# Forward pass of SSD, latent-attention and retention blocks with memory attention

A Trainium2 kernel in Tile, and a series of changes to it. Each change is traced through the code, then its result is given.

The kernel streams weight tiles from HBM into three `raw` buffers, splits each into a high and a low float32r part on ScalarE and VectorE, and multiplies them against feature tiles that are held split in the same way, accumulating in two `psg` tiles. `run_stream` walks the list of subs; ahead of each matmul it loads and splits later subs, waits in `drive` until the feature tiles are marked `done`, and after it calls `step_tasks`. Everything else (norms, convolutions, attention heads, gating) is written as Python generators that advance from `yield` to `yield` beside the stream and pass values through dictionaries such as `L0` and `L1`. Activations live in the `unit` and `half` pools, each with one tag and a fixed number of slots; short results pass through four `psb` banks counted by `free_banks`. The scheduler derives the semaphores from the order in which the code writes and reads each tile.

## The inputs

The reference program's inputs, by name, type and shape:

~~~text
x: float32 [1, 256, 2048]
mem: float32 [1, 256, 2048]
positions: int32 [1, 256]
mem_norm_w: float32 [2048]
norm0_w: float32 [2048]
w_in0: float32 [2048, 10272]
sc_conv_w: float32 [3, 1024]
ssd_conv_w: float32 [4, 3072]
ssd_conv_b: float32 [3072]
ssd_dt_bias: float32 [32]
ssd_a_log: float32 [32]
ssd_d: float32 [32]
ssd_norm_w: float32 [2048]
mem_k0: float32 [2048, 512]
mem_v0: float32 [2048, 512]
w_out0: float32 [3584, 2048]
norm1_w: float32 [2048]
w_in1: float32 [2048, 4416]
mla_q_norm_w: float32 [768]
mla_kv_norm_w: float32 [512]
mla_w_uq: float32 [768, 3072]
mla_w_ukv: float32 [512, 4096]
mem_k1: float32 [2048, 512]
mem_v1: float32 [2048, 512]
w_out1: float32 [2560, 2048]
final_norm_w: float32 [2048]
norm1_2: float32 [1, 2048]
norm2_2: float32 [1, 2048]
final_norm_2: float32 [2048]
ret_w_in_2: float32 [1, 2048, 12288]
ret_gn_gain_2: float32 [1, 8, 512]
ret_w_out_2: float32 [1, 4096, 2048]
gdn_w_in_2: float32 [0, 2048, 8224]
gdn_conv_w_2: float32 [0, 4, 6144]
gdn_a_log_2: float32 [0, 16]
gdn_dt_bias_2: float32 [0, 16]
gdn_norm_gain_2: float32 [0, 128]
gdn_w_out_2: float32 [0, 2048, 2048]
gla_w_in_2: float32 [0, 2048, 6160]
gla_w_gate_up_2: float32 [0, 16, 1024]
gla_gate_bias_2: float32 [0, 1024]
gla_norm_gain_2: float32 [0, 4, 512]
gla_w_out_2: float32 [0, 2048, 2048]
lru_w_in_2: float32 [0, 2048, 4096]
lru_conv_w_2: float32 [0, 4, 2048]
lru_conv_b_2: float32 [0, 2048]
lru_w_rgate_2: float32 [0, 16, 128, 128]
lru_b_rgate_2: float32 [0, 16, 128]
lru_w_igate_2: float32 [0, 16, 128, 128]
lru_b_igate_2: float32 [0, 16, 128]
lru_lambda_2: float32 [0, 2048]
lru_w_out_2: float32 [0, 2048, 2048]
mlp_w_up_2: float32 [1, 2048, 8192]
mlp_w_down_2: float32 [1, 8192, 2048]
~~~

## The kernel

This version passes the check below. Parts that the changes do not touch are left out, as marked.

~~~python
import numpy as np
import concourse.bass as bass
import concourse.tile as tile
from concourse import mybir
from concourse._compat import with_exitstack
F32 = mybir.dt.float32
F32R = mybir.dt.float32r
I32 = mybir.dt.int32
AF = mybir.ActivationFunctionType
ALU = mybir.AluOpType
AX = mybir.AxisListType
PSUM = bass.MemoryType.PSUM
D = 2048
T = 256
EPS = 1e-6
N_UNIT = 28
N_HALF = 15
N_SPLIT = 4
AHEAD = 2
MLP_PARTS = (6, 5, 5)
def rows(n, k0=0):
    return [(k0 + k, min(4, n - k)) for k in range(0, n, 4)]
def make_plan():
    plan = []
    def put(key, w, groups, c0, n=512, cols=None):
        plan.append((key, w, groups, np.arange(c0, c0 + n) if cols is None else cols))
    def put_a(key, w, c0, which=(0, 1)):
        for i in which:
            put(key + (i,), w, [(0, 8), (8, 8)], c0 + i * 256, 256)
    k16 = rows(16)
    put(("mv", 0), "mem_v0", [(0, 1), (1, 1), (2, 2)] + rows(12, 4), 0)
    put_a(("mk", 0), "mem_k0", 0)
    put(("mv", 1), "mem_v1", k16, 0)
    put_a(("mk", 1), "mem_k1", 0)
    for i in range(3):
        put(("dtm", i), "w_in0", k16, 9216 + i * 352, 352)
    put_a(("B",), "w_in0", 8192)
    put_a(("C",), "w_in0", 8704)
    for g in range(4):
        put_a(("xs", g), "w_in0", 6144 + g * 512)
        put_a(("sz", g), "w_in0", 4096 + g * 512)
    for j in range(2):
        for what, c0 in (("c", 1024), ("v", 2048), ("z", 3072), ("b", 0)):
            put_a(("sc", what, j), "w_in0", c0 + j * 512)
    for cb in range(4):
        put(("out0", cb), "w_out0", rows(4, 24) + rows(16, 8) + rows(8), cb * 512)
    for j in range(2):
        put(("cq", j), "w_in1", k16, j * 384, 384)
    for j in range(2):
        put(("ck", j), "w_in1", k16, 768 + j * 288, 288)
    put_a(("mq",), "w_in1", 3392)
    put_a(("mz",), "w_in1", 3904)
    r = np.arange(128)
    for pr in range(8):
        b = pr * 384
        put(("uq", pr), "mla_w_uq", rows(6), 0,
            cols=np.concatenate([b + r, b + 192 + r, b + 128 + r[:64], b + 320 + r[:64]]))
        b = pr * 512
        put(("ukv", pr), "mla_w_ukv", rows(4), 0,
            cols=np.concatenate([b + r, b + 256 + r, b + 128 + r, b + 384 + r]))
        put_a(("zc", pr // 2), "w_in1", 1344 + pr // 2 * 512, (pr % 2,))
    for cb in range(4):
        put(("out1", cb), "w_out1", [(16, 4)] + rows(16), cb * 512)
    def ret_pair(pr):
        put_a(("q", pr), "ret_w_in_2", pr * 512)
        put_a(("k", pr), "ret_w_in_2", 2048 + pr * 512)
        for h in (2 * pr, 2 * pr + 1):
            put(("v", h), "ret_w_in_2", k16, 4096 + h * 512)
            put(("g", h), "ret_w_in_2", k16, 8192 + h * 512)
# ... lines 70 to 78 left out
    for i, n in enumerate(MLP_PARTS):
        for j in range(j0, j0 + n):
            put_a(("up", j), "mlp_w_up_2", j * 512)
        for cb in range(4):
            put(("down", i, cb), "mlp_w_down_2", rows(4 * n, 4 * j0), cb * 512)
        j0 += n
    return plan
PLAN = make_plan()
VECS = [("mem_norm_w", 16), ("norm0_w", 16), ("norm1_w", 16), ("final_norm_w", 16), ("norm1_2", 16),
        ("norm2_2", 16), ("ssd_norm_w", 16), ("mla_q_norm_w", 6), ("mla_kv_norm_w", 4),
        ("sc_conv_w", 24), ("ssd_conv_w", 96), ("ssd_conv_b", 24), ("ret_gn_gain_2", 32)]
NVEC = sum(n for _, n in VECS)
# ... lines 91 to 96 left out
def block_kernel(ctx, tc, a, out):
    nc = tc.nc
    wraw = ctx.enter_context(tc.tile_pool(name="wraw", bufs=3))
    wsp = ctx.enter_context(tc.tile_pool(name="wsp", bufs=N_SPLIT))
    cst = ctx.enter_context(tc.tile_pool(name="cst", bufs=1))
    unit = ctx.enter_context(tc.tile_pool(name="unit", bufs=N_UNIT))
    half = ctx.enter_context(tc.tile_pool(name="half", bufs=N_HALF))
    tiny = ctx.enter_context(tc.tile_pool(name="tiny", bufs=24))
    psg = ctx.enter_context(tc.tile_pool(name="psg", bufs=2, space=PSUM))
    psb = ctx.enter_context(tc.tile_pool(name="psb", bufs=4, space=PSUM))
    serial = [0]
    free_banks = [4]
    def nm(s):
        serial[0] += 1
        return f"{s}_{serial[0]}"
    def U(shape, dt=F32, name="u"):
        return unit.tile(shape, dt, tag="u", name=nm(name))
    def H(shape, dt=F32, name="h"):
        return half.tile(shape, dt, tag="h", name=nm(name))
    def S(shape, name="s"):
        return tiny.tile(shape, F32, tag="t", name=nm(name))
    def C(shape, name, dt=F32):
        return cst.tile(shape, dt, name=name)
    def bank(shape, name):
        while free_banks[0] == 0:
            yield
        free_banks[0] -= 1
        return psb.tile(shape, F32, tag="b", name=nm(name))
    def rel():
        free_banks[0] += 1
    def wait(n):
        for _ in range(n):
            yield
    def tt(o, x, y, op):
        nc.vector.tensor_tensor(o, x, y, op)
# ... lines 132 to 136 left out
    def stt(o, x, s, y, o1, o2):
        nc.vector.scalar_tensor_tensor(o, x, s, y, o1, o2)
    def act(o, x, f, **kw):
        nc.scalar.activation(o, x, f, **kw)
    def mm(o, l, r, start, stop=True):
        nc.tensor.matmul(o, l, r, start=start, stop=stop, skip_group_check=True)
    def flat(ap):
        n = "abcd"[:ap.ndim - 1]
        return ap.rearrange(f"p {' '.join(n)} -> p ({' '.join(n)})")
    def split_to(hi, lo, x):
        nc.scalar.copy(hi, x)
        tt(lo, x, hi.bitcast(F32), ALU.subtract)
# ... lines 149 to 167 left out
    def col(name, i):
        return pv[:, voff[name] + i:voff[name] + i + 1]
# ... lines 170 to 178 left out
    class Feat:
# ... lines 180 to 183 left out
        def alloc(self, u, nk=4):
            for k in range(0, nk, 2):
                self.t[u * 2 + k // 2] = U([128, 2, 2, 256], F32R, self.name)
        def hi(self, kt, n=1):
            t = self.t[kt // 2]
            return t[:, kt % 2, 0, :] if n == 1 else t[:, :, 0, :]
        def lo(self, kt, n=1):
            t = self.t[kt // 2]
            return t[:, kt % 2, 1, :] if n == 1 else t[:, :, 1, :]
        def both(self, kt):
            return self.t[kt // 2][:, kt % 2, :, :].rearrange("p a c -> p (a c)")
        def mark(self, u, k0=0, n=4):
            self.done.update(u * 4 + k for k in range(k0, k0 + n))
        def write(self, kt, src, n=1):
# ... lines 198 to 204 left out
        def f(ps):
            return [("A", ps[:, i, :], (i * 128, (i + 1) * 128), i, 0) for i in range(nf)]
# ... lines 207 to 211 left out
        def f(ps):
            return [("B", ps[:, t, 0:ncols], (0, ncols), t, t) for t in range(2)]
# ... lines 214 to 218 left out
    def merged(post):
        def make(key, i):
            def f(ps):
                low = H([128, 2, 256], F32, "low")
                nc.scalar.copy(low, ps[:, :, 256:512])
                yield
                if key not in halves:
                    halves[key] = [U([128, 4, 256], F32, "blk"), 0]
                u = halves[key][0]
                tt(u[:, 2 * i:2 * i + 2, :], ps[:, :, 0:256], low, ALU.add)
                halves[key][1] += 1
                if halves[key][1] == 2:
                    halves.pop(key)
                    yield
                    yield from post(u)
            return f
        return make
    def add_job(entry, x, layout, post):
# ... lines 237 to 240 left out
        job.first = len(subs)
        for gi, (k0, nk) in enumerate(groups):
            off = woff.get(w, 0)
            n = 128 * nk * job.ncols
# ... lines 245 to 247 left out
            for s0 in range(0, nk, step):
                s = Job()
                s.job, s.gi, s.k0, s.nk, s.s0, s.src = job, gi, k0, nk, s0, src
                s.n = min(step, nk - s0)
                s.first = gi == 0 and s0 == 0
                s.last = gi == len(groups) - 1 and s0 + s.n >= nk
                subs.append(s)
        by_key[key] = job
    def emit_dma(m):
        s = subs[m]
        if m in pre_dma:
            pre_dma[m]()
        if s.s0 == 0:
            raw = wraw.tile([128, 2048], F32, tag="raw", name=nm("raw"))
            v = raw[:, 0:s.nk * s.job.ncols]
            (nc.scalar if m == 3 else nc.sync).dma_start(v, s.src)
            raws[(s.job.key, s.gi)] = v.rearrange("p (k c) -> p k c", c=s.job.ncols)
    def emit_split(m):
        s = subs[m]
        n, nc_ = s.n, s.job.ncols
        src = raws[(s.job.key, s.gi)][:, s.s0:s.s0 + n, :]
        hi = wsp.tile([128, 1024], F32R, tag="hi", name=nm("hi"))
        lo = wsp.tile([128, 1024], F32R, tag="lo", name=nm("lo"))
        hv_ = hi[:, 0:n * nc_].rearrange("p (k c) -> p k c", c=nc_)
        lv_ = lo[:, 0:n * nc_].rearrange("p (k c) -> p k c", c=nc_)
        split_to(hv_, lv_, src)
        splits[m] = (hv_, lv_)
    def emit_mm(m, only=None):
        s = subs[m]
        job = s.job
        if s.first and job.ps is None:
            job.ps = psg.tile([128, 2, 512], F32, tag="g", name=nm("g"))
        hv_, lv_ = splits[m]
        for k in range(s.n):
            kt = s.k0 + s.s0 + k
            xh, xl, xb = job.x.hi(kt), job.x.lo(kt), job.x.both(kt)
            for kind, dst, (c0, c1), bk, t in job.layout(job.ps):
                if only is not None and t != only:
                    continue
                wh, wl = hv_[:, k, c0:c1], lv_[:, k, c0:c1]
                if kind == "A":
                    trio = ((dst, wh, xb), (dst[:, 0:256], wl, xh))
                elif kind == "A3":
                    trio = ((dst, wh, xh), (dst, wh, xl), (dst, wl, xh))
                else:
                    sh, sl = xh[:, t * 128:t * 128 + 128], xl[:, t * 128:t * 128 + 128]
                    trio = ((dst, sh, wh), (dst, sh, wl), (dst, sl, wh))
                for d, l, r in trio:
                    mm(d, l, r, start=bk not in job.started, stop=False)
                    job.started.add(bk)
    def spawn(gen):
        tasks.append(gen)
    def step_tasks():
        for g in list(tasks):
# ... lines 302 to 305 left out
    def run_stream():
        n = len(subs)
        at = {"dma": 0, "split": 0}
        def dma_to(limit):
            while at["dma"] < n and at["dma"] <= limit:
                emit_dma(at["dma"])
                at["dma"] += 1
        def drive(cond):
            guard = 0
# ... lines 315 to 318 left out
        for m, s in enumerate(subs):
            if s.first and s.job.key in hooks:
                hooks[s.job.key]()
            while at["split"] < n and at["split"] <= m + (min(AHEAD, m) if m < n - 4 else 3):
                dma_to(at["split"])
                emit_split(at["split"])
                at["split"] += 1
            dma_to(min(at["split"] + 3, m + 3))
            drive(lambda: all(k in s.job.x.done for k in range(s.k0 + s.s0, s.k0 + s.s0 + s.n)))
            if m < n - 2:
                emit_mm(m)
                del splits[m]
                if s.last:
                    spawn(s.job.post(s.job.ps))
                step_tasks()
        for t in range(2):
            for m in (n - 2, n - 1):
                emit_mm(m, only=t)
            final_rows(subs[-1].job.ps, t)
        drive(lambda: not tasks)
    def evac_tr(feat, u, kp, ps, wcol):
        feat.write_scaled(u * 4 + kp, 2, lambda k: ps[:, k, :], lambda k: wcol(kp + k))
        feat.mark(u, kp, 2)
    def tr_block(src, feat, u, wcol, nk=4):
        feat.alloc(u, nk)
        held = []
        for kp in range(0, nk, 2):
            ps = yield from bank([128, 2, 256], "tr")
            for i in range(2):
                for t in range(2):
                    nc.tensor.transpose(ps[:, i, t * 128:(t + 1) * 128], src(t, kp + i), ident)
            held.append((kp, ps))
        yield
        for kp, ps in held:
            evac_tr(feat, u, kp, ps, wcol)
            rel()
    def tr_plain(dst, src):
        held = []
        for hp in range(2):
            ps = yield from bank([128, 2, 256], "trp")
            for i in range(2):
                for t in range(2):
                    h = hp * 2 + i
                    nc.tensor.transpose(ps[:, i, t * 128:(t + 1) * 128], src[:, t, h * 128:(h + 1) * 128], ident)
            held.append(ps)
        yield
        for hp in range(2):
            nc.scalar.copy(dst[:, hp * 2:hp * 2 + 2, :], held[hp])
            rel()
    def ssq(dst, src):
        junk = H(list(src.shape), F32, "junk")
        act(junk, src, AF.Square, accum_out=dst)
    def rstd_from(dst, sums, n, ncols):
        v = S([128, ncols])
        ts(v, sums, 1.0 / n, EPS, ALU.mult, ALU.add)
        nc.gpsimd.tensor_tensor(dst, v, mhalf[:, 0:ncols], ALU.pow)
    def token_stats(idx, cb, u):
        for t in range(2):
            ssq(part[:, idx, t, cb:cb + 1], u[:, t, :])
    def finish_stats(idx, slot, n, ncb=4):
        sm = S([128, 2])
        nc.vector.tensor_reduce(sm, part[:, idx, :, 0:ncb], AX.X, ALU.add)
        rstd_from(stat[:, slot, :], sm, n, 2)
    def bcast_rows(dst, rstd):
        ps = yield from bank([128, 256], "bc")
        for t in range(2):
            mm(ps[:, t * 128:(t + 1) * 128], rstd[:, t:t + 1].to_broadcast([128, 128]), ident, start=(t == 0))
        yield
        nc.scalar.copy(dst, ps)
        rel()
    def feat_rstd(dst, sqs, n):
        acc = sqs[0]
        for s in sqs[1:]:
            nc.gpsimd.tensor_tensor(acc, acc, s, ALU.add)
            yield
        nc.gpsimd.tensor_tensor(acc[:, 0:2, :], acc[:, 0:2, :], acc[:, 2:4, :], ALU.add)
        nc.gpsimd.tensor_tensor(acc[:, 0, :], acc[:, 0, :], acc[:, 1, :], ALU.add)
        yield
        yield
        ps = yield from bank([128, 2, 128], "fs")
        for t in range(2):
            mm(ps[:, t, :], acc[:, 0, t * 128:(t + 1) * 128], ones, start=(t == 0))
        yield
        rstd_from(dst, ps[:, :, 0], n, 2)
        rel()
        yield
    def three(dst, l, r, started, last=False):
        for i, (x, y) in enumerate(((l[0], r[0]), (l[0], r[1]), (l[1], r[0]))):
            mm(dst, x, y, start=(i == 0 and not started), stop=(last and i == 2))
    def parts(src, name):
        w = H([128, 2, 256], F32R, name)
        dst = [w[:, i, :] if src.ndim == 2 else w[:, i, :].rearrange("p (k c) -> p k c", c=128) for i in range(2)]
        nc.scalar.copy(dst[0], src)
        yield
        tt(dst[1], src, dst[0].bitcast(F32), ALU.subtract)
        return w[:, 0, :], w[:, 1, :]
    def mem_head(h, q, kT, v, mzs, feat, u, cnt):
        qp = yield from parts(q[:, h, :], "mqp")
        kp = yield from parts(kT[:, h, :], "mkp")
        yield
        ps = yield from bank([128, 2, 256], "ma.s")
        for t in range(2):
            three(ps[:, t, :], [x[:, t * 128:(t + 1) * 128] for x in qp], kp, t > 0, True)
        yield
        sc = 128 ** -0.5
        mx, nmx, sm, ri = S([128, 2]), S([128, 2]), S([128, 2]), S([128, 2])
        nc.vector.tensor_reduce(mx, ps, AX.X, ALU.max)
        ts(nmx, mx, -sc, None, ALU.mult)
        yield
        p = H([128, 2, 256], F32, "p")
        for t in range(2):
            act(p[:, t, :], ps[:, t, :], AF.Exp, bias=nmx[:, t:t + 1], scale=sc, accum_out=sm[:, t:t + 1])
        rel()
        yield
        nc.vector.reciprocal(ri, sm)
        for t in range(2):
            ts(p[:, t, :], p[:, t, :], ri[:, t:t + 1], None, ALU.mult)
        yield
        ps2 = yield from bank([128, 2, 256], "ma.t")
        for k in range(2):
            for t in range(2):
                nc.tensor.transpose(ps2[:, k, t * 128:(t + 1) * 128], p[:, t, k * 128:(k + 1) * 128], ident)
        yield
        ph, pl = H([128, 2, 256], F32R, "ph"), H([128, 2, 256], F32R, "pl")
        nc.scalar.copy(ph, ps2)
        yield
        tt(pl, ps2, ph.bitcast(F32), ALU.subtract)
        rel()
        vp = yield from parts(v[:, :, h * 128:(h + 1) * 128], "mvp")
        yield
        ps3 = yield from bank([128, 256], "ma.o")
        for k in range(2):
            three(ps3, [x[:, k * 128:(k + 1) * 128] for x in vp], (ph[:, k, :], pl[:, k, :]), k > 0, k == 1)
        yield
        y = p[:, 0, :]
        tt(y, ps3, mzs[:, h, :], ALU.mult)
        rel()
        yield
        feat.write(u * 4 + h, y)
        feat.mark(u, h, 1)
        cnt.append(h)
    def mem_attention(qT, kT, v, mzs, feat, u):
        feat.alloc(u)
        cnt = []
        for h in range(4):
            spawn(mem_head(h, qT, kT, v, mzs, feat, u, cnt))
            yield from wait(7)
        while len(cnt) < 4:
            yield
    xres = {}
    memt, h0, y0, h1 = Feat("mem"), Feat("h0"), Feat("y0"), Feat("h1")
    cqT, ckT, y1, h2 = Feat("cq"), Feat("ck"), Feat("y1"), Feat("h2")
    yr, h3, hid = Feat("yr"), Feat("h3"), Feat("hid")
    memu, kv, L0, L1, RT = {}, {}, {}, {}, {}
    def load_t(src, u, name):
        t = U([128, 4, 256], F32, name)
        nc.sync.dma_start(flat(t), src[u])
        return t
    def start():
        nc.scalar.dma_start(pv, a["c_vec"])
        memu[0] = U([128, 4, 256], F32, "mem")
        def load_mem(u, lo, hi, eng=nc.sync):
            if u not in memu:
                memu[u] = U([128, 4, 256], F32, "mem")
            eng.dma_start(flat(memu[u])[:, lo:hi], a["mem"][u][:, lo:hi])
        pre_dma[0] = lambda: load_mem(0, 0, 256)
        pre_dma[1] = lambda: load_mem(0, 256, 512)
        pre_dma[2] = lambda: load_mem(0, 512, 1024)
        for u in range(1, 4):
            pre_dma[2 * u + 1] = lambda u=u: load_mem(u, 0, 1024, nc.scalar)
        nc.vector.memset(ones, 1.0)
        nc.gpsimd.memset(mhalf, -0.5)
        spawn(prep_mem())
        spawn(setup())
        spawn(prep_x())
    def setup():
        yield
        nc.scalar.dma_start(flat(sq), a["c_sq"][:, 0:384])
        trs = H([128, 128], F32, "trs")
        nc.scalar.dma_start(trs, a["c_sq"][:, 384:512])
        nc.scalar.dma_start(invf, a["c_inv"])
        for i, n in enumerate(("ssd_dt_bias", "ssd_a_log", "ssd_d")):
            nc.scalar.dma_start(hv[:, i, :], a[n].partition_broadcast(128))
        yield from wait(4)
        nc.vector.tensor_copy(trs_r, trs)
        dv = hv[:, 2, :].rearrange("p (f two) -> p f two", two=2)
        nc.gpsimd.tensor_copy(dcol[0:64, :], dv[0:64, :, 0])
        nc.gpsimd.tensor_copy(dcol[64:128, :], dv[64:128, :, 1])
        o1, o2 = voff["final_norm_w"], voff["norm1_2"]
        nc.gpsimd.tensor_tensor(cw, pv[:, o1:o1 + 16], pv[:, o2:o2 + 16], ALU.mult)
    def prep_mem():
        sqs = []
        for u in range(4):
            memt.alloc(u)
            for kp, nk in ((0, 1), (1, 1), (2, 2)) if u == 0 else ((0, 2), (2, 2)):
                memt.write_scaled(u * 4 + kp, nk, lambda k: memu[u][:, kp + k, :],
                                  lambda k: col("mem_norm_w", u * 4 + kp + k))
                memt.mark(u, kp, nk)
                yield
            s = U([128, 4, 256], F32, "msq")
            act(s, memu.pop(u), AF.Square)
            sqs.append(s)
        yield from feat_rstd(stat[:, RM, :], sqs, D)
        rbm = H([128, 256], F32, "rbm")
        yield from bcast_rows(rbm, stat[:, RM, :])
        L0["rbm"] = rbm
    def prep_x():
        yield from wait(4)
        xu, sqs = [], []
        for u in range(4):
            xu.append(load_t(a["xt"], u, "xt"))
            yield from wait(2)
            s = U([128, 4, 256], F32, "xsq")
            act(s, xu[u], AF.Square)
            sqs.append(s)
        r0 = S([128, 2])
        yield from feat_rstd(r0, sqs, D)
        rb0 = H([128, 256], F32, "rb0")
        yield from bcast_rows(rb0, r0)
        yield
        for u in range(4):
            tt(xu[u], xu[u], rb0.unsqueeze(1).to_broadcast([128, 4, 256]), ALU.mult)
            yield
            h0.alloc(u)
            for kp in (0, 2):
                h0.write_scaled(u * 4 + kp, 2, lambda k: xu[u][:, kp + k, :],
                                lambda k: col("norm0_w", u * 4 + kp + k))
                yield
            h0.mark(u)
    def post_mv(i):
        def f(ps):
            u = U([128, 2, 512], F32, "v")
            nc.scalar.copy(u, ps)
            while "rbm" not in L0:
                yield
            for t in range(2):
                ts(u[:, t, :], u[:, t, :], stat[:, RM, t:t + 1], None, ALU.mult)
            kv["v", i] = u
            yield
        return f
    def post_mk(i):
        def f(ps):
            while "rbm" not in L0:
                yield
            kT = U([128, 4, 256], F32, "kT")
            tt(kT, ps, L0["rbm"].unsqueeze(1).to_broadcast([128, 4, 256]), ALU.mult)
            kv["k", i] = kT
            yield
        return f
    def rope_tables():
        tab = U([128, 3, 256], F32, "tab")
        L1["tab"] = tab
        posi = H([128, 256], I32, "posi")
        nc.sync.dma_start(posi, a["positions"][0].partition_broadcast(128))
        yield from wait(4)
        ang, kf, kh, r = (H([128, 256], F32, "rt") for _ in range(4))
        nc.vector.tensor_copy(ang, posi)
        ts(ang, ang, invf[:, 0:1], None, ALU.mult)
        yield
        big = float(1.5 * 2 ** 23)
        ts(kf, ang, float(np.float32(1.0 / (2 * np.pi))), None, ALU.mult)
        ts(kf, kf, big, None, ALU.add)
        ts(kf, kf, big, None, ALU.subtract)
        yield
        bigh = float(1.5 * 2 ** 35)
# ... lines 584 to 614 left out
        def f(ps):
            if i == 0:
                L0["mq"] = U([128, 2, 512], F32, "mq")
                L0["mz"] = U([128, 2, 512], F32, "mz")
                raw = H([128, 2, 32], F32, "dtr")
                nc.vector.tensor_copy(raw, ps[:, :, 0:32])
                nc.scalar.copy(L0["mq"][:, :, 0:320], ps[:, :, 32:352])
                spawn(dt_task(raw))
                yield
            elif i == 1:
                nc.scalar.copy(L0["mq"][:, :, 320:512], ps[:, :, 0:192])
                act(L0["mz"][:, :, 0:160], ps[:, :, 192:352], AF.Silu)
                yield
                L0["qT"] = U([128, 4, 256], F32, "qT")
                yield from tr_plain(L0["qT"], L0.pop("mq"))
            else:
                act(L0["mz"][:, :, 160:512], ps[:, :, 0:352], AF.Silu)
                yield
                zT = U([128, 4, 256], F32, "zT")
                yield from tr_plain(zT, L0.pop("mz"))
                yield
                yield from mem_attention(L0.pop("qT"), kv.pop(("k", 0)), kv.pop(("v", 0)), zT, y0, 6)
        return f
    def dt_task(raw):
# ... lines 639 to 645 left out
        yield
        ts(w, u, 1.0, None, ALU.add)
        yield
        act(m, w, AF.Ln)
        yield
        ts(w, w, -1.0, None, ALU.add)
        ts(d, w, 0.0, None, ALU.is_equal)
        tt(w, w, d, ALU.add)
        nc.vector.reciprocal(w, w)
        yield
        tt(w, w, m, ALU.mult)
        tt(w, w, d, ALU.add)
        tt(w, w, u, ALU.mult)
        stt(dts, z, 0.0, w, ALU.max, ALU.add)
        yield
        for t in range(2):
# ... lines 662 to 664 left out
        ps = yield from bank([128, 32], "sfx")
        mm(ps, trs_r.bitcast(F32), da[:, 0, :], start=True)
        yield
        act(sfx, ps, AF.Exp)
        rel()
    def conv(src, dst, wname, bname, nw, K, f0):
        for f in range(4):
            full = col(wname, (K - 1) * nw + f0 + f)
            act(dst[:, f, :], src[:, f, :], AF.Identity, scale=full,
                bias=0.0 if bname is None else col(bname, f0 + f))
        yield
        for f in range(4):
            for s in range(1, K):
                stt(dst[:, f, s:], src[:, f, 0:256 - s], col(wname, (K - 1 - s) * nw + f0 + f), dst[:, f, s:],
                    ALU.mult, ALU.add)
            if f % 2:
                yield
    def post_conv(key, f0):
        def f(ps):
            u = U([128, 4, 256], F32, "xbc")
            yield from conv(ps, u, "ssd_conv_w", "ssd_conv_b", 24, 4, f0)
            act(u, u, AF.Silu)
            L0[key] = u
        return f
    def post_sz(g):
        def f(ps):
            act(ps, ps, AF.Silu)
            L0["sz", g] = ps
            yield
            yield from ssd_group(g)
        return f
    def ssd_seg(g, hh, t, cb, segs):
        b = g * 8 + hh * 4
        rs = []
        for src in (dah, dal):
            r = H([128, 4, 128], F32R, "rhs")
            nc.gpsimd.tensor_tensor(
                r, tri.unsqueeze(1).to_broadcast([128, 4, 128]),
                src.bitcast(F32)[:, t, b:b + 4].unsqueeze(2).to_broadcast([128, 4, 128]), ALU.mult)
            rs.append(r)
            yield
        ps = yield from bank([128, 512], "seg")
        for i, r in enumerate(rs):
            mm(ps, trs_r, flat(r), start=(i == 0), stop=(i == 1))
        yield
        e = H([128, 4, 128], F32, "e")
        act(flat(e), ps, AF.Exp)
        rel()
        yield
        tt(e, e, cb[:, 0 if t == 0 else 2, :].unsqueeze(1).to_broadcast([128, 4, 128]), ALU.mult)
        segs[hh, t] = e
    def ssd_group(g):
# ... lines 717 to 804 left out
        def f(u):
            if what == "c":
                L0["c"] = u
            elif what == "v":
                tt(u, u, L0.pop("c"), ALU.mult)
                yield
                cv = U([128, 4, 256], F32, "scv")
                yield from conv(u, cv, "sc_conv_w", None, 8, 3, j * 4)
                L0["cv"] = cv
            elif what == "z":
                act(u, u, AF.Silu)
                yield
                cv = L0.pop("cv")
                tt(cv, cv, u, ALU.mult)
                L0["cz"] = cv
            else:
                cz = L0.pop("cz")
                tt(cz, u, cz, ALU.mult)
                yield
                y0.alloc(j)
                for fp in (0, 2):
                    y0.write(j * 4 + fp, cz[:, fp:fp + 2, :], 2)
                y0.mark(j)
            yield
        return f
    def post_res(cb, idx, feat, wcol, fin):
        def f(ps):
            x = xres[cb]
            for t in range(2):
                tt(x[:, t, :], x[:, t, :], ps[:, t, :], ALU.add)
            yield
            yield from tr_block(lambda t, k: x[:, t, k * 128:(k + 1) * 128], feat, cb, wcol)
            token_stats(idx, cb, x)
            if cb == 3:
                yield
                fin()
# ... lines 841 to 856 left out
        def f(ps):
            while "r1" not in L1:
                yield
            if j == 0:
                for t in range(2):
                    L1["cq", t] = U([128, 768], F32, "cq")
            for t in range(2):
                act(L1["cq", t][:, j * 384:(j + 1) * 384], ps[:, t, 0:384], AF.Copy, scale=stat[:, R1, t:t + 1])
            for t in range(2):
                ssq(part[:, 3, t, j:j + 1], L1["cq", t][:, j * 384:(j + 1) * 384])
            yield
            if j == 1:
                finish_stats(3, RQ, 768, 2)
                yield
                for t in range(2):
                    ts(L1["cq", t], L1["cq", t], stat[:, RQ, t:t + 1], None, ALU.mult)
                yield
                for u, nk in ((0, 4), (1, 2)):
                    yield from tr_block(
                        lambda t, k, u=u: L1["cq", t][:, (u * 4 + k) * 128:(u * 4 + k + 1) * 128],
                        cqT, u, lambda k, u=u: col("mla_q_norm_w", u * 4 + k), nk)
                for t in range(2):
                    L1.pop(("cq", t))
        return f
    def post_ck(j):
        def f(ps):
            if j == 0:
                for t in range(2):
                    L1["ck", t] = U([128, 576], F32, "ck")
            for t in range(2):
                act(L1["ck", t][:, j * 288:(j + 1) * 288], ps[:, t, 0:288], AF.Copy, scale=stat[:, R1, t:t + 1])
            w = 288 if j == 0 else 224
            for t in range(2):
                ssq(part[:, 4, t, j:j + 1], L1["ck", t][:, j * 288:j * 288 + w])
            yield
            if j == 1:
                ck = [L1.pop(("ck", t)) for t in range(2)]
                finish_stats(4, RK, 512, 2)
                kr = H([128, 2, 2, 64], F32, "kr")
                for t in range(2):
                    for d in range(2):
                        nc.gpsimd.tensor_copy(kr[:, t, d, :], ck[t][:, 512:576])
                yield
                for t in range(2):
                    ts(ck[t][:, 0:512], ck[t][:, 0:512], stat[:, RK, t:t + 1], None, ALU.mult)
                p2 = yield from bank([128, 256], "krT")
                for t in range(2):
                    nc.tensor.transpose(p2[:, t * 128:(t + 1) * 128], flat(kr[:, t, :, :]), ident)
                yield
                krT = H([128, 256], F32, "krT")
                nc.scalar.copy(krT, p2)
                rel()
                yield
                while "rope" not in L1:
                    yield
                yield from tr_block(lambda t, k: ck[t][:, k * 128:(k + 1) * 128], ckT, 0,
                                    lambda k: col("mla_kv_norm_w", k))
                tmp = H([128, 256], F32, "tmp")
                swap_mul(tmp, krT)
                tt(krT, krT, L1["tab"][:, 0, :], ALU.mult)
                tt(krT, krT, tmp, ALU.add)
                nc.scalar.copy(ks[:, 0, :], krT)
                yield
                for i in range(2):
                    d, z = slice(i * 64, i * 64 + 64), slice(64 - i * 64, 128 - i * 64)
                    tt(ks[d, 1 + i, :], krT[d, :], ks.bitcast(F32)[d, 0, :], ALU.subtract)
                    ts(ks[z, 1 + i, :], krT[z, :], 0.0, None, ALU.mult)
                L1["krope"] = True
        return f
    def post_z1(key, fn):
        def f(ps):
            while "rb1" not in L1:
                yield
            u = ps
            tt(u, u, L1["tab"][:, 2, :].unsqueeze(1).to_broadcast([128, 4, 256]), ALU.mult)
            yield
            if fn:
                act(u, u, AF.Silu)
            L1[key] = u
            if key == ("mz",):
                yield
                yield from mem_attention(L1.pop(("mq",)), kv.pop(("k", 1)), kv.pop(("v", 1)), L1.pop(("mz",)), y1, 4)
        return f
    def swap_mul(dst, src):
        for i in range(4):
            d, s = i * 32, (i ^ 1) * 32
            tt(dst[d:d + 32, :], src[s:s + 32, :], L1["tab"][s:s + 32, 1, :], ALU.mult)
    def post_uq(pr):
        def f(ps):
            v = flat(ps)
            vq = v[:, 0:512].rearrange("p (h c) -> p h c", c=256)
            qx = H([128, 2, 256], F32, "qx")
            q0, xr = qx[:, 0, :].rearrange("p (h c) -> p h c", c=128), qx[:, 1, :]
            nc.scalar.copy(q0, vq[:, :, 0:128])
            q1 = H([128, 2, 2, 128], F32R, "q1")
            nc.scalar.copy(q1[:, 0, :, :], vq[:, :, 128:256])
            swap_mul(xr, v[:, 512:768])
            tt(v[:, 512:768], v[:, 512:768], L1["tab"][:, 0, :], ALU.mult)
            yield
            tt(q1[:, 1, :, :], vq[:, :, 128:256], q1.bitcast(F32)[:, 0, :, :], ALU.subtract)
            tt(xr, v[:, 512:768], xr, ALU.add)
            qs = H([128, 2, 256], F32R, "qs")
            yield
            for d in range(2):
                m, o_ = slice(d * 64, d * 64 + 64), slice(64 - d * 64, 128 - d * 64)
                nc.scalar.copy(qs[m, d, :], xr[m, :])
            yield
            for d in range(2):
                m, o_ = slice(d * 64, d * 64 + 64), slice(64 - d * 64, 128 - d * 64)
                tt(qs[o_, d, :], xr[m, :], qs.bitcast(F32)[m, d, :], ALU.subtract)
            L1["q", pr] = (q0, q1, qs)
        return f
    def post_ukv(pr):
        def f(ps):
            vk = ps[:, 0, :].rearrange("p (h c) -> p h c", c=256)
            kk = U([128, 2, 2, 256], F32R, "kk")
            nc.scalar.copy(kk[:, 0, :, :], vk)
            vv = H([128, 2, 256], F32R, "vv")
            nc.scalar.copy(vv[:, 0, :], ps[:, 1, 0:256])
            kv1 = H([128, 2, 256], F32, "kv1")
            k0, v1 = kv1[:, 0, :].rearrange("p (h c) -> p h c", c=128), kv1[:, 1, :]
            nc.scalar.copy(k0, vk[:, :, 0:128])
            nc.scalar.copy(v1, ps[:, 1, 256:512])
            yield
            tt(kk[:, 1, :, :], vk, kk.bitcast(F32)[:, 0, :, :], ALU.subtract)
            tt(vv[:, 1, :], ps[:, 1, 0:256], vv.bitcast(F32)[:, 0, :], ALU.subtract)
            while ("q", pr) not in L1 or "krope" not in L1:
                yield
            yield
            qs = L1.pop(("q", pr))
            spawn(attend(pr, 0, qs, kk, vv, k0, v1))
            yield from wait(3)
            spawn(attend(pr, 1, qs, kk, vv, k0, v1))
        return f
    def attend(pr, h, q, kk, vv, k0, v1):
        sc = 192 ** -0.5
        q0, q1, qs = q
        cols = ((0, 128), (256, 512))
        dst = ((0, 128), (128, 384))
        s = yield from bank([128, 512], "at.s")
        mm(s[:, 0:128], q0[:, h, :], k0[:, h, :], start=True)
        for t in range(2):
            for k_ in (ks[:, 0, :], ks[:, 1 + h, :]):
                mm(s[:, t * 256:(t + 1) * 256], qs[:, h, t * 128:(t + 1) * 128], k_, start=False)
        three(s[:, 256:512], (q1[:, 0, h, :], q1[:, 1, h, :]), (kk[:, 0, h, :], kk[:, 1, h, :]), True, True)
        yield
        for c0 in (0, 384):
            tt(s[:, c0:c0 + 128], s[:, c0:c0 + 128], cmask, ALU.add)
        mx, nmx, sm, ri = S([128, 2]), S([128, 2]), S([128, 2]), S([128, 2])
        for t, (c0, c1) in enumerate(cols):
            nc.vector.tensor_reduce(mx[:, t:t + 1], s[:, c0:c1], AX.X, ALU.max)
        ts(nmx, mx, -sc, None, ALU.mult)
        yield
        p = H([128, 384], F32, "p")
        for t in range(2):
            act(p[:, dst[t][0]:dst[t][1]], s[:, cols[t][0]:cols[t][1]], AF.Exp, bias=nmx[:, t:t + 1], scale=sc,
                accum_out=sm[:, t:t + 1])
        rel()
        yield
        nc.vector.reciprocal(ri, sm)
        for t, (c0, c1) in enumerate(dst):
            ts(p[:, c0:c1], p[:, c0:c1], ri[:, t:t + 1], None, ALU.mult)
        yield
        p2 = yield from bank([128, 384], "at.t")
        for i in range(3):
            nc.tensor.transpose(p2[:, i * 128:(i + 1) * 128], p[:, i * 128:(i + 1) * 128], ident)
        yield
        pT, p1, y = H([128, 2, 256], F32R, "pT"), p[:, 0:128], p[:, 128:384]
        nc.scalar.copy(pT[:, 0, :], p2[:, 0:256])
        nc.scalar.copy(p1, p2[:, 256:384])
        yield
        tt(pT[:, 1, :], p2[:, 0:256], pT.bitcast(F32)[:, 0, :], ALU.subtract)
        rel()
        yield
        po = yield from bank([128, 256], "at.o")
        hc = slice(h * 128, (h + 1) * 128)
        three(po, (vv[:, 0, hc], vv[:, 1, hc]), (pT[:, 0, :], pT[:, 1, :]), False)
        mm(po[:, 128:256], v1[:, hc], p1, start=False)
        yield
        nc.scalar.copy(y, po)
        rel()
        u, i = divmod(2 * pr + h, 4)
        while ("zc", u) not in L1:
            yield
        yield
        tt(y, y, L1["zc", u][:, i, :], ALU.mult)
        if 2 * u not in y1.t:
            y1.alloc(u)
        yield
        y1.write(u * 4 + i, y)
        y1.mark(u, i, 1)
    def fin2():
        finish_stats(5, RF, D)
        def scale_x():
            rot2 = H([128, 2, 256], F32, "rot")
            rb2 = H([128, 256], F32, "rb2")
            nc.sync.dma_start(flat(rot2), a["c_rot"])
            w = [U([128, 1024], F32, "fw") for _ in range(2)]
            for i in range(2):
                nc.sync.dma_start(w[i], a["final_norm_w"][i * 1024:(i + 1) * 1024].partition_broadcast(128))
            yield
            for cb in range(4):
# ... lines 1059 to 1074 left out
        def f(ps):
            while "rot" not in RT:
                yield
            rot2 = RT["rot"]
            u = U([128, 2, 2, 256], F32, key)
            v = ps.rearrange("p (h e) c -> p h e c", e=2)
            cs = rot2[:, 0, :].unsqueeze(1).to_broadcast([128, 2, 256])
            sn = rot2[:, 1, :].unsqueeze(1).to_broadcast([128, 2, 256])
            t1 = H([128, 2, 256], F32, "t1")
            tt(t1, v[:, :, 1, :], sn, ALU.mult)
            tt(u[:, :, 0, :], v[:, :, 0, :], cs, ALU.mult)
            tt(u[:, :, 0, :], u[:, :, 0, :], t1, ALU.subtract)
            yield
            tt(t1, v[:, :, 1, :], cs, ALU.mult)
            tt(u[:, :, 1, :], v[:, :, 0, :], sn, ALU.mult)
            tt(u[:, :, 1, :], u[:, :, 1, :], t1, ALU.add)
            RT[key, pr] = u
        return f
    def post_v(h):
        def f(ps):
            vh, vl = U([128, 2, 512], F32R, "vh"), U([128, 2, 512], F32R, "vl")
            for t in range(2):
                act(vh[:, t, :], ps[:, t, :], AF.Copy, scale=stat[:, R2, t:t + 1])
            yield
            for t in range(2):
                stt(vl[:, t, :], ps[:, t, :], stat[:, R2, t:t + 1], vh.bitcast(F32)[:, t, :],
                    ALU.mult, ALU.subtract)
            yield
            yield from ret_head(h, vh, vl)
        return f
    def post_g(h):
        def f(ps):
            u = U([128, 2, 512], F32, "g")
            for t in range(2):
                act(u[:, t, :], ps[:, t, :], AF.Silu, scale=stat[:, R2, t:t + 1])
            RT["g", h] = u
            yield
# ... lines 1112 to 1161 left out
        def f(ps):
            for t in range(2):
                tt(xres[cb][:, t, :], xres[cb][:, t, :], ps[:, t, :], ALU.add)
            yield
# ... lines 1166 to 1176 left out
        def f(r):
            act(r, r, AF.Relu)
            yield
            tt(r, r, r, ALU.mult)
            yield
            hid.alloc(j)
            for kp in (0, 2):
                hid.write(j * 4 + kp, r[:, kp:kp + 2, :], 2)
            hid.mark(j)
# ... lines 1186 to 1193 left out
        def f(ps):
            for t in range(2):
                add_down(cb, ps, t)
            yield
            if part_i == last_part:
                token_stats(0, cb, xres[cb])
                yield
                for t in range(2):
                    xw[cb, t] = H([128, 512], F32, "xw")
                    tt(xw[cb, t], xres[cb][:, t, :], gain(cb, t), ALU.mult)
                yield
# ... lines 1205 to 1287 left out
_PLAIN = ["x", "positions", "ssd_dt_bias", "ssd_a_log", "ssd_d", "final_norm_w", "final_norm_2"]
# ... lines 1289 to 1327 left out
def kernel(**inputs):
# ... lines 1329 to 1333 left out
    for name, v in lay_out(inputs).items():
        arrays[f"in_{name}_dram"] = v
        aps[name] = nc.dram_tensor(f"in_{name}_dram", v.shape, mybir.dt.from_np(v.dtype), kind="ExternalInput").ap()
    out = nc.dram_tensor("out_0_dram", (1, T, D), F32, kind="ExternalOutput").ap()
# ... lines 1338 to 1342 left out
~~~

## The check

Each version is built for the chip and then run in the instruction-level simulator with its race detector on. The run must end, and the outputs must be finite and agree with the reference within bounds. A version can fail by a data race (a PSUM bank conflict among them), a semaphore race, a deadlock, NaN or inf, wrong values, a read of memory that it has not written, or a refusal by the build. The simulator fills memory that was never written with NaN and refuses most reads of bytes that still belong to an earlier tile. Tile gives a tile its slot at its first write; tiles of one tag take their slots in the order in which the code first writes them, while other ready work may be reordered; a deadlock over slots is found when the kernel is built.

## Change 1, to the kernel above

~~~diff
--- before.py
+++ after.py
@@ -523,7 +523,7 @@
         yield from bcast_rows(rbm, stat[:, RM, :])
         L0["rbm"] = rbm
     def prep_x():
-        yield from wait(4)
+        yield from wait(7)
         xu, sqs = [], []
         for u in range(4):
             xu.append(load_t(a["xt"], u, "xt"))
@@ -537,14 +537,14 @@
         yield from bcast_rows(rb0, r0)
         yield
         for u in range(4):
-            tt(xu[u], xu[u], rb0.unsqueeze(1).to_broadcast([128, 4, 256]), ALU.mult)
-            yield
             h0.alloc(u)
             for kp in (0, 2):
+                tt(xu[u][:, kp:kp + 2, :], xu[u][:, kp:kp + 2, :], rb0.unsqueeze(1).to_broadcast([128, 2, 256]),
+                   ALU.mult)
                 h0.write_scaled(u * 4 + kp, 2, lambda k: xu[u][:, kp + k, :],
                                 lambda k: col("norm0_w", u * 4 + kp + k))
-                yield
-            h0.mark(u)
+                h0.mark(u, kp, 2)
+                yield
     def post_mv(i):
         def f(ps):
             u = U([128, 2, 512], F32, "v")
@@ -673,12 +673,12 @@
             act(dst[:, f, :], src[:, f, :], AF.Identity, scale=full,
                 bias=0.0 if bname is None else col(bname, f0 + f))
         yield
-        for f in range(4):
-            for s in range(1, K):
+        for s in range(1, K):
+            for f in range(4):
                 stt(dst[:, f, s:], src[:, f, 0:256 - s], col(wname, (K - 1 - s) * nw + f0 + f), dst[:, f, s:],
                     ALU.mult, ALU.add)
-            if f % 2:
-                yield
+                if f % 2:
+                    yield
     def post_conv(key, f0):
         def f(ps):
             u = U([128, 4, 256], F32, "xbc")
~~~

The change starts `prep_x` three steps later, scales and marks `h0` two feature tiles at a time, and swaps the tap and tile loops in `conv`, with a yield after every second tile. Two things are to be checked: whether `conv` has set `L0["cv"]` and `L0[key]` before their consumers take them, and whether each `h0` pair is fully scaled and written before `mark` admits its matmuls.

The second half of a `"v"` block sums in its step 2, multiplies in step 3 and runs the four `act` of `conv` in step 4. With `K` 3 the taps yield four times, so `L0["cv"] = cv` comes in step 9. The two `"z"` jobs hold 16 tiles of 256 columns each and a split holds 1024, so they take at least 8 subs; `L0.pop("cv")` is in the `"z"` task's step 4, which is step 12 of the `"v"` task. With `K` 4 there are six yields and `L0[key] = u` comes in step 10, while `post_sz` enters `ssd_group` in step 12. Each tile `f` still takes its taps with `s` rising, so the sums are unchanged.

In the `h0` loop `kp` is 0 and 2, so the `tt` covers each of the four tiles once. `write_scaled` follows on the same two tiles, and only then `h0.mark(u, kp, 2)` adds those two indices. `emit_mm(m)` comes after `drive` has found its tiles in `done`, so every matmul is emitted behind the writes it reads and waits for them.

Verdict: it passes the check.

Result: the version passed the check.

## Change 2, on top of change 1

This one passes the check and is taken as given; some later changes start from it.

~~~diff
--- before.py
+++ after.py
@@ -13,8 +13,8 @@
 D = 2048
 T = 256
 EPS = 1e-6
-N_UNIT = 28
-N_HALF = 15
+N_UNIT = 29
+N_HALF = 13
 N_SPLIT = 4
 AHEAD = 2
 MLP_PARTS = (6, 5, 5)
@@ -386,11 +386,13 @@
         yield
         nc.scalar.copy(dst, ps)
         rel()
+    def add_up(acc, s):
+        if acc:
+            nc.gpsimd.tensor_tensor(acc[0], acc[0], s, ALU.add)
+        else:
+            acc.append(s)
     def feat_rstd(dst, sqs, n):
         acc = sqs[0]
-        for s in sqs[1:]:
-            nc.gpsimd.tensor_tensor(acc, acc, s, ALU.add)
-            yield
         nc.gpsimd.tensor_tensor(acc[:, 0:2, :], acc[:, 0:2, :], acc[:, 2:4, :], ALU.add)
         nc.gpsimd.tensor_tensor(acc[:, 0, :], acc[:, 0, :], acc[:, 1, :], ALU.add)
         yield
@@ -517,20 +519,20 @@
                 yield
             s = U([128, 4, 256], F32, "msq")
             act(s, memu.pop(u), AF.Square)
-            sqs.append(s)
+            add_up(sqs, s)
         yield from feat_rstd(stat[:, RM, :], sqs, D)
         rbm = H([128, 256], F32, "rbm")
         yield from bcast_rows(rbm, stat[:, RM, :])
         L0["rbm"] = rbm
     def prep_x():
-        yield from wait(7)
+        yield from wait(4)
         xu, sqs = [], []
         for u in range(4):
             xu.append(load_t(a["xt"], u, "xt"))
             yield from wait(2)
             s = U([128, 4, 256], F32, "xsq")
             act(s, xu[u], AF.Square)
-            sqs.append(s)
+            add_up(sqs, s)
         r0 = S([128, 2])
         yield from feat_rstd(r0, sqs, D)
         rb0 = H([128, 256], F32, "rb0")
~~~

## Change 3, on top of change 1

~~~diff
--- before.py
+++ after.py
@@ -386,11 +386,13 @@
         yield
         nc.scalar.copy(dst, ps)
         rel()
+    def add_up(acc, s):
+        if acc:
+            nc.gpsimd.tensor_tensor(acc[0], acc[0], s, ALU.add)
+        else:
+            acc.append(s)
     def feat_rstd(dst, sqs, n):
         acc = sqs[0]
-        for s in sqs[1:]:
-            nc.gpsimd.tensor_tensor(acc, acc, s, ALU.add)
-            yield
         nc.gpsimd.tensor_tensor(acc[:, 0:2, :], acc[:, 0:2, :], acc[:, 2:4, :], ALU.add)
         nc.gpsimd.tensor_tensor(acc[:, 0, :], acc[:, 0, :], acc[:, 1, :], ALU.add)
         yield
~~~

The change adds a helper `add_up`, which adds a tile into the first entry of a list, and removes from `feat_rstd` the loop over `sqs[1:]`. Two things are to be checked: whether `sqs[0]` holds the sum of all four blocks' squares when `feat_rstd` folds it, and whether the `msq` and `xsq` tiles leave their `unit` slots in time for later first writes.

`prep_mem` and `prep_x` each run `sqs.append(s)` four times, so each list holds four tiles of [128, 4, 256], one for every 512 features. `feat_rstd` takes `acc = sqs[0]` and goes straight to the fold of `acc[:, 2:4, :]` into `acc[:, 0:2, :]` and of tile 1 into tile 0. Both folds stay inside block 0. The matmul with `ones` then sums 512 squares for each token, and `rstd_from(dst, ps[:, :, 0], n, 2)` divides by `n`, which is `D`, 2048. Blocks 1 to 3 are missing from both statistics.

The `msq` and `xsq` tiles of blocks 1 to 3 now have one accessor, the `AF.Square` that writes them, so their `unit` slots come free right after it, earlier than when GpSimd still had to read them. The slots hold.

The short sum makes both reciprocal roots too large. `rb0` carries the one into every `h0` tile; `stat[:, RM, :]` and `rbm` carry the other into `v` and `kT`. All numbers stay finite, and the output leaves its bounds.

Verdict: it gives wrong values.

Result: the version gave wrong values.

~~~text
output 0 (1, 256, 2048): relative error 1.296e+00 (under 2e-2 is asked for); farthest at (0, 112, 163): -10.444597244262695 for 7.041413307189941
~~~

## Change 4, to the kernel above

~~~diff
--- before.py
+++ after.py
@@ -13,8 +13,8 @@
 D = 2048
 T = 256
 EPS = 1e-6
-N_UNIT = 28
-N_HALF = 15
+N_UNIT = 29
+N_HALF = 13
 N_SPLIT = 4
 AHEAD = 2
 MLP_PARTS = (6, 5, 5)
@@ -405,20 +405,16 @@
     def three(dst, l, r, started, last=False):
         for i, (x, y) in enumerate(((l[0], r[0]), (l[0], r[1]), (l[1], r[0]))):
             mm(dst, x, y, start=(i == 0 and not started), stop=(last and i == 2))
-    def parts(src, name):
-        w = H([128, 2, 256], F32R, name)
-        dst = [w[:, i, :] if src.ndim == 2 else w[:, i, :].rearrange("p (k c) -> p k c", c=128) for i in range(2)]
-        nc.scalar.copy(dst[0], src)
-        yield
-        tt(dst[1], src, dst[0].bitcast(F32), ALU.subtract)
-        return w[:, 0, :], w[:, 1, :]
+    def parts(src, shape, name):
+        hi, lo = U(shape, F32R, name + "h"), U(shape, F32R, name + "l")
+        nc.scalar.copy(hi, src)
+        yield
+        tt(lo, src, hi.bitcast(F32), ALU.subtract)
+        return hi, lo
     def mem_head(h, q, kT, v, mzs, feat, u, cnt):
-        qp = yield from parts(q[:, h, :], "mqp")
-        kp = yield from parts(kT[:, h, :], "mkp")
-        yield
         ps = yield from bank([128, 2, 256], "ma.s")
         for t in range(2):
-            three(ps[:, t, :], [x[:, t * 128:(t + 1) * 128] for x in qp], kp, t > 0, True)
+            three(ps[:, t, :], [x[:, h, t * 128:(t + 1) * 128] for x in q], [x[:, h, :] for x in kT], t > 0, True)
         yield
         sc = 128 ** -0.5
         mx, nmx, sm, ri = S([128, 2]), S([128, 2]), S([128, 2]), S([128, 2])
@@ -444,11 +440,10 @@
         yield
         tt(pl, ps2, ph.bitcast(F32), ALU.subtract)
         rel()
-        vp = yield from parts(v[:, :, h * 128:(h + 1) * 128], "mvp")
         yield
         ps3 = yield from bank([128, 256], "ma.o")
         for k in range(2):
-            three(ps3, [x[:, k * 128:(k + 1) * 128] for x in vp], (ph[:, k, :], pl[:, k, :]), k > 0, k == 1)
+            three(ps3, [x[:, k, h * 128:(h + 1) * 128] for x in v], (ph[:, k, :], pl[:, k, :]), k > 0, k == 1)
         yield
         y = p[:, 0, :]
         tt(y, ps3, mzs[:, h, :], ALU.mult)
@@ -460,9 +455,13 @@
     def mem_attention(qT, kT, v, mzs, feat, u):
         feat.alloc(u)
         cnt = []
+        qT = yield from parts(qT, [128, 4, 256], "mq")
+        kT = yield from parts(kT, [128, 4, 256], "mk")
+        v = yield from parts(v, [128, 2, 512], "mv")
+        yield
         for h in range(4):
             spawn(mem_head(h, qT, kT, v, mzs, feat, u, cnt))
-            yield from wait(7)
+            yield from wait(4)
         while len(cnt) < 4:
             yield
     xres = {}
@@ -945,25 +944,25 @@
         def f(ps):
             v = flat(ps)
             vq = v[:, 0:512].rearrange("p (h c) -> p h c", c=256)
-            qx = H([128, 2, 256], F32, "qx")
-            q0, xr = qx[:, 0, :].rearrange("p (h c) -> p h c", c=128), qx[:, 1, :]
+            q0 = H([128, 2, 128], F32, "q0")
             nc.scalar.copy(q0, vq[:, :, 0:128])
             q1 = H([128, 2, 2, 128], F32R, "q1")
             nc.scalar.copy(q1[:, 0, :, :], vq[:, :, 128:256])
-            swap_mul(xr, v[:, 512:768])
-            tt(v[:, 512:768], v[:, 512:768], L1["tab"][:, 0, :], ALU.mult)
+            xr = H([128, 2, 256], F32, "xr")
+            swap_mul(xr[:, 1, :], v[:, 512:768])
+            tt(xr[:, 0, :], v[:, 512:768], L1["tab"][:, 0, :], ALU.mult)
             yield
             tt(q1[:, 1, :, :], vq[:, :, 128:256], q1.bitcast(F32)[:, 0, :, :], ALU.subtract)
-            tt(xr, v[:, 512:768], xr, ALU.add)
+            tt(xr[:, 0, :], xr[:, 0, :], xr[:, 1, :], ALU.add)
             qs = H([128, 2, 256], F32R, "qs")
             yield
             for d in range(2):
                 m, o_ = slice(d * 64, d * 64 + 64), slice(64 - d * 64, 128 - d * 64)
-                nc.scalar.copy(qs[m, d, :], xr[m, :])
+                nc.scalar.copy(qs[m, d, :], xr[m, 0, :])
             yield
             for d in range(2):
                 m, o_ = slice(d * 64, d * 64 + 64), slice(64 - d * 64, 128 - d * 64)
-                tt(qs[o_, d, :], xr[m, :], qs.bitcast(F32)[m, d, :], ALU.subtract)
+                tt(qs[o_, d, :], xr[m, 0, :], qs.bitcast(F32)[m, d, :], ALU.subtract)
             L1["q", pr] = (q0, q1, qs)
         return f
     def post_ukv(pr):
~~~

The change splits memory attention's `qT`, `kT` and `v` once into whole unit tiles, spaces heads closer, rearranges `post_uq`'s half tiles, and resizes the pools to 29 and 13. Two things are to be checked: whether 29 `unit` slots hold the six `parts` tiles beside everything then live, and whether 13 `half` slots serve `post_uq`, `post_ukv` and `attend` while `p` waits for `L1["zc", u]`.

The six `parts` tiles are first written over four steps, while their three sources are last read by the subtracts, so `unit` grows by three. No write in the circle below waits for a `unit` slot.

Tasks step once per sub: `uq` has 3, `ukv` 2, a `zc` half 4. With the last `mz` post as step 1, `attend` takes `p` in steps 11, 14, 20 and 23, memory heads three and four in 20 and 24. Pair 0's `y` lies in `p` until `y1.write` in step 25. Step 25's `po` and `ps3` matmuls on TensorE can still free pair 1's `pT` and memory head three's `ph` and `pl`; then these six `p`, pair 1's `vv` and `kv1`, and pair 2's `q0`, `q1`, `xr`, `qs` and `vv`, all first written by step 24, fill 13 slots.

Pair 2's `kv1` needs a fourteenth for `nc.scalar.copy(k0, vk[:, :, 0:128])`. `tc.manual_schedule()` has ScalarE and VectorE issue their instructions in the order written, and their queues are strict FIFO (the Trainium skill, PSUM). Step 25's split copy stands behind it, VectorE's `tt(lo, ...)` waits for that, and the `xr` subtract and the `y1` writes follow. Pair 1's heads need `nc.scalar.copy(y, po)` or `pT`, memory head three its product on VectorE, memory head four `ph`, pair 2's scores `k0`. Nothing frees; unsplit weights keep three `raw` slots, and the next load waits.

Verdict: it deadlocks.

Result: the version deadlocked.

~~~text
DeadlockException: Deadlock detected!
Tile raw_1426_8622 (needed by I-8623, InstDMACopy from kernel.py::263) is waiting for a slot of tag 'raw' of pool 'wraw' (bufs=3); all of that tag's slots are held by raw_1392_8414, raw_1407_8513, raw_1417_8581.
Tile kv1_1398_8458 (needed by I-8459, InstTensorCopy from kernel.py::977) is waiting for a slot of tag 'h' of pool 'half' (bufs=13); all of that tag's slots are held by kv1_1323_8052, p_1283_7855, p_1309_7990, p_1359_8248, p_1360_8251, p_1384_8398, p_1395_8449, q0_1375_8351, q1_1376_8353, qs_1389_8409, vv_1322_8050, vv_1397_8456, xr_1377_8355.
If the tiles on a line above must be live at the same time, raise bufs= for their tag or give some of them another tag.
  line 1337, in kernel: with _tile.TileContext(nc) as tc:
~~~

## Change 5, on top of change 2

~~~diff
--- before.py
+++ after.py
@@ -13,8 +13,8 @@
 D = 2048
 T = 256
 EPS = 1e-6
-N_UNIT = 29
-N_HALF = 13
+N_UNIT = 28
+N_HALF = 15
 N_SPLIT = 4
 AHEAD = 2
 MLP_PARTS = (6, 5, 5)
@@ -260,7 +260,7 @@
         if s.s0 == 0:
             raw = wraw.tile([128, 2048], F32, tag="raw", name=nm("raw"))
             v = raw[:, 0:s.nk * s.job.ncols]
-            (nc.scalar if m == 3 else nc.sync).dma_start(v, s.src)
+            nc.sync.dma_start(v, s.src)
             raws[(s.job.key, s.gi)] = v.rearrange("p (k c) -> p k c", c=s.job.ncols)
     def emit_split(m):
         s = subs[m]
@@ -477,30 +477,31 @@
         nc.sync.dma_start(flat(t), src[u])
         return t
     def start():
-        nc.scalar.dma_start(pv, a["c_vec"])
+        nc.sync.dma_start(pv[:, 0:16], a["c_vec"][:, 0:16])
         memu[0] = U([128, 4, 256], F32, "mem")
-        def load_mem(u, lo, hi, eng=nc.sync):
+        def load_mem(u, lo, hi):
             if u not in memu:
                 memu[u] = U([128, 4, 256], F32, "mem")
-            eng.dma_start(flat(memu[u])[:, lo:hi], a["mem"][u][:, lo:hi])
+            nc.sync.dma_start(flat(memu[u])[:, lo:hi], a["mem"][u][:, lo:hi])
         pre_dma[0] = lambda: load_mem(0, 0, 256)
         pre_dma[1] = lambda: load_mem(0, 256, 512)
         pre_dma[2] = lambda: load_mem(0, 512, 1024)
         for u in range(1, 4):
-            pre_dma[2 * u + 1] = lambda u=u: load_mem(u, 0, 1024, nc.scalar)
+            pre_dma[2 * u + 1] = lambda u=u: load_mem(u, 0, 1024)
         nc.vector.memset(ones, 1.0)
         nc.gpsimd.memset(mhalf, -0.5)
         spawn(prep_mem())
         spawn(setup())
         spawn(prep_x())
     def setup():
-        yield
-        nc.scalar.dma_start(flat(sq), a["c_sq"][:, 0:384])
+        yield from wait(5)
+        nc.sync.dma_start(pv[:, 16:], a["c_vec"][:, 16:])
+        nc.sync.dma_start(flat(sq), a["c_sq"][:, 0:384])
         trs = H([128, 128], F32, "trs")
-        nc.scalar.dma_start(trs, a["c_sq"][:, 384:512])
-        nc.scalar.dma_start(invf, a["c_inv"])
+        nc.sync.dma_start(trs, a["c_sq"][:, 384:512])
+        nc.sync.dma_start(invf, a["c_inv"])
         for i, n in enumerate(("ssd_dt_bias", "ssd_a_log", "ssd_d")):
-            nc.scalar.dma_start(hv[:, i, :], a[n].partition_broadcast(128))
+            nc.sync.dma_start(hv[:, i, :], a[n].partition_broadcast(128))
         yield from wait(4)
         nc.vector.tensor_copy(trs_r, trs)
         dv = hv[:, 2, :].rearrange("p (f two) -> p f two", two=2)
@@ -525,7 +526,7 @@
         yield from bcast_rows(rbm, stat[:, RM, :])
         L0["rbm"] = rbm
     def prep_x():
-        yield from wait(4)
+        yield from wait(7)
         xu, sqs = [], []
         for u in range(4):
             xu.append(load_t(a["xt"], u, "xt"))
~~~

The change moves the scalar-queue loads shown to the sync queue, loads `pv` in two pieces, delays `setup` and `prep_x`, and returns the pools to 28 and 15. Two things are to be checked: whether `pv[:, 16:]`, `sq` and the other `setup` tiles are written before their first readers, and whether no sync-queue load waits for a slot whose release depends on a load behind it.

`wait(5)` yields five times, so `setup` emits the loads of `pv[:, 16:]`, `sq`, `trs`, `invf` and `hv` in its step 6. `prep_mem`, spawned beside it, reads only the `mem_norm_w` columns, the first sixteen in `VECS`, loaded in `start`; its `bcast_rows` with `ident` comes in step 14. `setup` reads `trs`, `hv` and `pv` in step 10, and `prep_x` reads `norm0_w` after its own statistics. Each reader is emitted behind its load and waits for it.

`pre_dma[3]`, `pre_dma[5]` and `pre_dma[7]` stand right before the `raw` loads of memory tiles 4, 8 and 12, so no weight's matmul needs a `memu` load behind it. Loads run at most three subs past the splits, so a `raw` slot is freed by splits already emitted, and a `wsp` slot by the matmul four subs back. Through the last `xt` load, in step 14, the code first writes 4 `memu`, 8 `memt`, 4 `msq`, 4 `xt`, 3 `xsq` and one `v`: 24 tiles for 28 `unit` slots. Every wait on the sync queue points to earlier code.

Verdict: it passes the check.

Result: the version passed the check.

## Change 6, on top of change 2

~~~diff
--- before.py
+++ after.py
@@ -13,8 +13,8 @@
 D = 2048
 T = 256
 EPS = 1e-6
-N_UNIT = 29
-N_HALF = 13
+N_UNIT = 28
+N_HALF = 15
 N_SPLIT = 4
 AHEAD = 2
 MLP_PARTS = (6, 5, 5)
@@ -260,7 +260,7 @@
         if s.s0 == 0:
             raw = wraw.tile([128, 2048], F32, tag="raw", name=nm("raw"))
             v = raw[:, 0:s.nk * s.job.ncols]
-            (nc.scalar if m == 3 else nc.sync).dma_start(v, s.src)
+            nc.sync.dma_start(v, s.src)
             raws[(s.job.key, s.gi)] = v.rearrange("p (k c) -> p k c", c=s.job.ncols)
     def emit_split(m):
         s = subs[m]
@@ -477,30 +477,31 @@
         nc.sync.dma_start(flat(t), src[u])
         return t
     def start():
-        nc.scalar.dma_start(pv, a["c_vec"])
+        nc.sync.dma_start(pv[:, 0:16], a["c_vec"][:, 0:16])
         memu[0] = U([128, 4, 256], F32, "mem")
-        def load_mem(u, lo, hi, eng=nc.sync):
+        def load_mem(u, lo, hi):
             if u not in memu:
                 memu[u] = U([128, 4, 256], F32, "mem")
-            eng.dma_start(flat(memu[u])[:, lo:hi], a["mem"][u][:, lo:hi])
+            nc.sync.dma_start(flat(memu[u])[:, lo:hi], a["mem"][u][:, lo:hi])
         pre_dma[0] = lambda: load_mem(0, 0, 256)
         pre_dma[1] = lambda: load_mem(0, 256, 512)
         pre_dma[2] = lambda: load_mem(0, 512, 1024)
         for u in range(1, 4):
-            pre_dma[2 * u + 1] = lambda u=u: load_mem(u, 0, 1024, nc.scalar)
+            pre_dma[2 * u + 1] = lambda u=u: load_mem(u, 0, 1024)
         nc.vector.memset(ones, 1.0)
         nc.gpsimd.memset(mhalf, -0.5)
         spawn(prep_mem())
         spawn(setup())
         spawn(prep_x())
     def setup():
-        yield
-        nc.scalar.dma_start(flat(sq), a["c_sq"][:, 0:384])
+        yield from wait(5)
+        nc.sync.dma_start(pv[:, 16:], a["c_vec"][:, 16:])
+        nc.sync.dma_start(flat(sq), a["c_sq"][:, 0:384])
         trs = H([128, 128], F32, "trs")
-        nc.scalar.dma_start(trs, a["c_sq"][:, 384:512])
-        nc.scalar.dma_start(invf, a["c_inv"])
+        nc.sync.dma_start(trs, a["c_sq"][:, 384:512])
+        nc.sync.dma_start(invf, a["c_inv"])
         for i, n in enumerate(("ssd_dt_bias", "ssd_a_log", "ssd_d")):
-            nc.scalar.dma_start(hv[:, i, :], a[n].partition_broadcast(128))
+            nc.sync.dma_start(hv[:, i, :], a[n].partition_broadcast(128))
         yield from wait(4)
         nc.vector.tensor_copy(trs_r, trs)
         dv = hv[:, 2, :].rearrange("p (f two) -> p f two", two=2)
@@ -519,7 +520,7 @@
                 yield
             s = U([128, 4, 256], F32, "msq")
             act(s, memu.pop(u), AF.Square)
-            add_up(sqs, s)
+            sqs.append(s)
         yield from feat_rstd(stat[:, RM, :], sqs, D)
         rbm = H([128, 256], F32, "rbm")
         yield from bcast_rows(rbm, stat[:, RM, :])
~~~

The change moves the scalar-queue loads shown to the sync queue, loads `pv` in two pieces, delays `setup`, restores pool sizes 28 and 15, and appends each `msq` tile to `sqs`. Two things are to be checked: whether `pv[:, 16:]` and `sq` are written before their first readers, and whether `sqs[0]` in `prep_mem` holds all four blocks' squares when `feat_rstd` folds it.

`wait(5)` puts the loads of `pv[:, 16:]`, `sq`, `trs`, `invf` and `hv` into step 6 of `setup`. `prep_mem` reads the `mem_norm_w` columns only, which lead `VECS` and are loaded in `start`, and it reaches `bcast_rows` with `ident` in step 14. `setup` reads `pv` for `cw` in step 10; `prep_x` squares its last block in step 13 and takes `norm0_w` after that. The loads precede their readers.

`prep_mem` appends each `msq` tile, so `sqs` has four entries of 512 features each. `feat_rstd` in the version it starts from has no loop over the list: it takes `acc = sqs[0]`, folds `acc[:, 2:4, :]` into `acc[:, 0:2, :]`, then tile 1 into tile 0. The sum covers block 0 alone, yet `rstd_from` divides by `D`, 2048. `prep_x` still calls `add_up`, so its own sum is whole.

The result in `stat[:, RM, :]` is too large. `post_mv` multiplies every `v` by it and `post_mk` every `kT` through `rbm`, so memory attention in both layers works on wrongly scaled keys and values. Nothing stops the run; the finished output is wrong.

Verdict: it gives wrong values.

Result: the version gave wrong values.

~~~text
output 0 (1, 256, 2048): relative error 1.277e+00 (under 2e-2 is asked for); farthest at (0, 28, 931): 7.21069860458374 for -10.213167190551758
~~~

## Change 7, on top of change 2

~~~diff
--- before.py
+++ after.py
@@ -13,8 +13,8 @@
 D = 2048
 T = 256
 EPS = 1e-6
-N_UNIT = 29
-N_HALF = 13
+N_UNIT = 28
+N_HALF = 15
 N_SPLIT = 4
 AHEAD = 2
 MLP_PARTS = (6, 5, 5)
@@ -260,7 +260,7 @@
         if s.s0 == 0:
             raw = wraw.tile([128, 2048], F32, tag="raw", name=nm("raw"))
             v = raw[:, 0:s.nk * s.job.ncols]
-            (nc.scalar if m == 3 else nc.sync).dma_start(v, s.src)
+            nc.sync.dma_start(v, s.src)
             raws[(s.job.key, s.gi)] = v.rearrange("p (k c) -> p k c", c=s.job.ncols)
     def emit_split(m):
         s = subs[m]
@@ -477,17 +477,17 @@
         nc.sync.dma_start(flat(t), src[u])
         return t
     def start():
-        nc.scalar.dma_start(pv, a["c_vec"])
+        nc.sync.dma_start(pv[:, 0:16], a["c_vec"][:, 0:16])
         memu[0] = U([128, 4, 256], F32, "mem")
-        def load_mem(u, lo, hi, eng=nc.sync):
+        def load_mem(u, lo, hi):
             if u not in memu:
                 memu[u] = U([128, 4, 256], F32, "mem")
-            eng.dma_start(flat(memu[u])[:, lo:hi], a["mem"][u][:, lo:hi])
+            nc.sync.dma_start(flat(memu[u])[:, lo:hi], a["mem"][u][:, lo:hi])
         pre_dma[0] = lambda: load_mem(0, 0, 256)
         pre_dma[1] = lambda: load_mem(0, 256, 512)
         pre_dma[2] = lambda: load_mem(0, 512, 1024)
         for u in range(1, 4):
-            pre_dma[2 * u + 1] = lambda u=u: load_mem(u, 0, 1024, nc.scalar)
+            pre_dma[2 * u + 1] = lambda u=u: load_mem(u, 0, 1024)
         nc.vector.memset(ones, 1.0)
         nc.gpsimd.memset(mhalf, -0.5)
         spawn(prep_mem())
@@ -519,13 +519,13 @@
                 yield
             s = U([128, 4, 256], F32, "msq")
             act(s, memu.pop(u), AF.Square)
-            add_up(sqs, s)
+            sqs.append(s)
         yield from feat_rstd(stat[:, RM, :], sqs, D)
         rbm = H([128, 256], F32, "rbm")
         yield from bcast_rows(rbm, stat[:, RM, :])
         L0["rbm"] = rbm
     def prep_x():
-        yield from wait(4)
+        yield from wait(7)
         xu, sqs = [], []
         for u in range(4):
             xu.append(load_t(a["xt"], u, "xt"))
~~~

The change issues the weight, `memu` and `pv[:, 0:16]` loads on the sync queue, restores pool sizes 28 and 15, delays `prep_x`, and has both preparation tasks differ, `prep_mem` appending its squares to `sqs`. Two things are to be checked: whether `sqs[0]` in `prep_mem` holds all four blocks' squares when `feat_rstd` folds it, and whether every `pv` column that `col` returns has been written.

`prep_mem` appends its four `msq` tiles, and `feat_rstd` in the version it starts from folds `acc = sqs[0]` alone. That entry holds the squares of 512 features, while `rstd_from` divides by `D`, 2048, so `stat[:, RM, :]` and `rbm` are wrong. This is a fault, but it yields finite numbers and could show only when the finished output is compared.

The diff replaces `nc.scalar.dma_start(pv, a["c_vec"])`, which filled every column of `pv`, by a load of `pv[:, 0:16]`. In the order of `VECS` these sixteen are `mem_norm_w`; `final_norm_w` lies at 48 to 63 and `norm1_2` at 64 to 79. `setup` is unchanged: it yields once, loads `sq`, `trs`, `invf` and `hv` in step 2, and after `wait(4)` runs `nc.gpsimd.tensor_tensor(cw, pv[:, o1:o1 + 16], pv[:, o2:o2 + 16], ALU.mult)` in step 6. Both operands are columns of `pv` that the load has not filled. The simulator stops at that read, ahead of any comparison of outputs. A chip would multiply leftover bytes there, and `norm0_w` in `prep_x` meets the same hole.

Verdict: it reads memory that it has not written, or goes out of bounds.

Result: the version read memory that it had not written, or went out of bounds.

~~~text
RuntimeError: Attempt to read data for sbuf tensor pv_83 (id: 10) accessed memory that's uninitialized
~~~
